# A change to a kernel

A Trainium2 kernel in Tile for eight cores. Each change is traced through the code before it is run; then its result is given, and at the end why.

## The inputs

From the reference program:

~~~python
D_MODEL = 2048
BATCH = 1
SEQ = 512
DEPTH = 1
D_MIX = D_MODEL
NSA_WIDTH = D_MIX // 2
NSA_HEAD_DIM = 64
NSA_HEADS = NSA_WIDTH // NSA_HEAD_DIM
NSA_KV_HEADS = 4
NSA_GROUP = NSA_HEADS // NSA_KV_HEADS
NSA_KV_WIDTH = NSA_KV_HEADS * NSA_HEAD_DIM
CMP_BLOCK = 32
CMP_STRIDE = 16
CMP_HIDDEN = 4 * NSA_HEAD_DIM
SEL_BLOCK = 64
SEL_TOP = 8
SEL_BONUS = 1.0e4
WINDOW = 512
Q_BLOCK = 128
HGRN_WIDTH = D_MIX - NSA_WIDTH
HGRN_HEAD_DIM = 128
HGRN_HEADS = HGRN_WIDTH // HGRN_HEAD_DIM
HGRN_CHUNK = 64
EPS = 1e-6
NEG_INF = -1e30
IN_SPLITS = [NSA_WIDTH] + [NSA_KV_WIDTH] * 6 + [3 * NSA_HEADS, NSA_WIDTH] + [HGRN_WIDTH] * 4
D_IN = sum(IN_SPLITS)
kernel_name = "hymba_nsa_hgrn2_layer"
_drawn_inputs = setup_float32
def setup_float32(seed: int = 0) -> dict:
    key = jax.random.key(0)
    ks = jax.random.split(key, 16)
    nrm = lambda k, shape, s: jax.random.normal(k, shape, dtype=jnp.float32) * s
    gain = lambda k, shape: 1.0 + nrm(k, shape, 0.02)
    return {
        "x": nrm(ks[0], (BATCH, SEQ, D_MODEL), 1.0),
        "norm_in": gain(ks[1], (DEPTH, D_MODEL)),
        "w_in": nrm(ks[2], (DEPTH, D_MODEL, D_IN), D_MODEL ** -0.5),
        "cmp_pe_k": nrm(ks[3], (DEPTH, CMP_BLOCK, NSA_HEAD_DIM), 0.1),
        "cmp_w1_k": nrm(ks[4], (DEPTH, CMP_BLOCK * NSA_HEAD_DIM, CMP_HIDDEN), (CMP_BLOCK * NSA_HEAD_DIM) ** -0.5),
        "cmp_w2_k": nrm(ks[5], (DEPTH, CMP_HIDDEN, NSA_HEAD_DIM), CMP_HIDDEN ** -0.5),
        "cmp_pe_v": nrm(ks[6], (DEPTH, CMP_BLOCK, NSA_HEAD_DIM), 0.1),
        "cmp_w1_v": nrm(ks[7], (DEPTH, CMP_BLOCK * NSA_HEAD_DIM, CMP_HIDDEN), (CMP_BLOCK * NSA_HEAD_DIM) ** -0.5),
        "cmp_w2_v": nrm(ks[8], (DEPTH, CMP_HIDDEN, NSA_HEAD_DIM), CMP_HIDDEN ** -0.5),
        "lower_bounds": nrm(ks[9], (DEPTH + 1, HGRN_WIDTH), 0.1),
        "nsa_out_norm": gain(ks[10], (DEPTH, NSA_WIDTH)),
        "hgrn_out_norm": gain(ks[11], (DEPTH, HGRN_WIDTH)),
        "w_out": nrm(ks[12], (DEPTH, D_MIX, D_MODEL), D_MIX ** -0.5),
        "final_norm": gain(ks[13], (D_MODEL,)),
    }
def setup_float32(seed=0):
    import zlib
    import numpy as np
    out = dict(_drawn_inputs(seed))
    spreads = {}
    factors = {'norm_in': 2.769,
     'cmp_pe_k': 8.0,
     'nsa_out_norm': 32.608,
     'hgrn_out_norm': 31.459,
     'final_norm': 7.692,
     'cmp_pe_v': 4.57}
    for name, (base, spread) in spreads.items():
        noise = np.random.default_rng([zlib.crc32(name.encode()), seed]).standard_normal(out[name].shape)
        drawn = base * np.exp(spread * noise) if base else spread * noise
        out[name] = __import__('jax').numpy.asarray(drawn.astype(out[name].dtype))
    for name, factor in factors.items():
        out[name] = (out[name] * factor).astype(out[name].dtype)
    return out
def setup_inputs():
    return {k: jnp.asarray(v).astype(jnp.bfloat16) for k, v in setup_float32(0).items()}
~~~

## The kernel

This version passes the check below. Parts that the changes do not touch are left out, as marked.

~~~python
import numpy as np
import ml_dtypes
import concourse.bass as bass
from concourse import mybir
BF = mybir.dt.bfloat16
F32 = mybir.dt.float32
ACT = mybir.ActivationFunctionType
ALU = mybir.AluOpType
AX = mybir.AxisListType
S = 512
D = 2048
NT = 4
NK = 16
NEG = -1e30
EPS = 1e-6
def input_shard_spec():
    return {}
def _consts():
    p = np.arange(128)[:, None]
    f = np.arange(128)[None, :]
    ident = (p == f).astype(np.float32)
# ... lines 22 to 34 left out
    for l in range(7):
        L = 1 << l
        same = (p // (2 * L)) == (f // (2 * L))
# ... lines 38 to 67 left out
def kernel(tc, ins, outs):
# ... lines 69 to 72 left out
    sp = nc.sync
# ... lines 74 to 81 left out
    with tc.sbuf_pool(name="sb", bufs=1) as sb, tc.sbuf_pool(name="wk", bufs=3) as wk, \
            tc.psum_pool(name="ps", bufs=1) as ps:
        NB = {"mm": 3, "st": 2, "ob": 2, "pm": 1}
        def bank(tag="mm", dt=F32):
            return ps.tile([128, 512 if dt == F32 else 1024], dt, name=tag, tag=tag, bufs=NB[tag])
        mhalf = sb.tile([128, 8], F32, name="mhalf")
        nc.gpsimd.memset(mhalf[:], -0.5)
        def rpow(dst, src):
            nc.gpsimd.tensor_tensor(dst, src, mhalf[:, 0:src.shape[1]], op=ALU.pow)
        identt = sb.tile([128, 128], BF, name="identt")
        ident = identt[:]
        sp.dma_start(out=ident, in_=idram[:, :])
# ... lines 94 to 97 left out
        sp.dma_start(out=grow[0:16, :], in_=ins["norm_in"][0].rearrange("(k p) -> k p", p=128))
# ... lines 99 to 109 left out
        wT1 = sb.tile([128, NK, 128], BF, name="wT1")
        wT2 = sb.tile([128, NK, 128], BF, name="wT2")
        wT3 = sb.tile([128, NK, 128], BF, name="wT3")
        wT4 = sb.tile([128, NK, 128], BF, name="wT4")
# ... lines 114 to 126 left out
        sp.dma_start(out=maug[:].rearrange("p i c -> p (i c)"), in_=sdram[bass.ds(pid, 1), :].to_broadcast([128, NT * 64]))
        maug4 = maug[:].rearrange("p i (h c) -> p i h c", h=2)
        kaug = [sb.tile([128, 512], BF, name=f"kaug{b}") for b in range(2)]
        kcaug = sb.tile([128, 128], BF, name="kcaug")
        nc.gpsimd.memset(kcaug[0:64, :], 0.0)
        sp.dma_start(out=kaug[0][64:72, :], in_=adram[:, 0:512])
        sp.dma_start(out=kaug[1][64:72, :], in_=adram[:, 512:1024])
        sp.dma_start(out=kcaug[64:72, :], in_=adram[:, 1024:1152])
# ... lines 135 to 137 left out
        sp.dma_start(out=cp[:], in_=cdram[:, :])
# ... lines 139 to 148 left out
        sp.dma_start(out=w1[:, 0], in_=ins["cmp_w1_k"][0].rearrange("(k p) c -> p k c", p=128))
        sp.dma_start(out=w1[:, 1], in_=ins["cmp_w1_v"][0].rearrange("(k p) c -> p k c", p=128))
        w2 = sb.tile([128, 2, 128], BF, name="w2")
        sp.dma_start(out=w2[:, :, 0:64], in_=ins["cmp_w2_k"][0].rearrange("(k p) c -> p k c", p=128))
        sp.dma_start(out=w2[:, :, 64:128], in_=ins["cmp_w2_v"][0].rearrange("(k p) c -> p k c", p=128))
        wload(wN2, 0, pid * 128 + 5680, 128)
        wload(wN2, 128, pid * 128 + 6704, 128)
        wo = sb.tile([128, NK, 256], BF, name="wo")
# ... lines 157 to 160 left out
        xres = sb.tile([128, NT, 256], BF, name="xres")
        sp.dma_start(out=xres[:], in_=x2[:, :, bass.ds(pid * 256, 256)])
        fbc = sb.tile([128, 256], BF, name="fbc")
        sp.dma_start(out=fbc[:], in_=ins["final_norm"][None, bass.ds(pid * 256, 256)].to_broadcast([128, 256]))
# ... lines 165 to 168 left out
        pr = bank("pm", BF)
        nc.tensor.transpose(pr[:, 0:128], rows[:], ident)
# ... lines 171 to 173 left out
        nc.vector.tensor_tensor(dl[:], cols[:, 96:97], cols[:, 97:98], op=ALU.subtract)
        ogn = sb.tile([128, 2], F32, name="ogn")
        nc.vector.tensor_copy(ogn[:], cols[:, 98:100])
        thl = sb.tile([128, 1], F32, name="thl")
        nc.scalar.activation(thl[:], dl[:], ACT.Tanh, scale=0.5)
        fB = sb.tile([128, 1], F32, name="fB")
        fA = sb.tile([128, 1], F32, name="fA")
        fnB = sb.tile([128, 1], F32, name="fnB")
        nc.vector.tensor_scalar(fB[:], thl[:], -0.25, 0.25, op0=ALU.mult, op1=ALU.add)
        nc.vector.tensor_scalar(fA[:], fB[:], -1.0, 1.0, op0=ALU.mult, op1=ALU.add)
        nc.vector.tensor_scalar(fnB[:], fB[:], -1.0, None, op0=ALU.mult)
        hT = sb.tile([128, NK, S], BF, name="hT", tag="hT")
        bf_ = bank()
        ss2 = sb.tile([128, NT, 2], F32, name="ss2")
        def transpose_x(i):
            ti = slice(i * 128, (i + 1) * 128)
            for g in range(2):
                pt = bank("st" if g else "mm", BF)
                for k in range(8):
                    kk = 8 * g + k
                    nc.tensor.transpose(pt[:, k * 128:(k + 1) * 128], xt[:, i, kk * 128:(kk + 1) * 128], ident)
                nd = 4 if g else 8
                nc.vector.tensor_tensor(hT[:, 8 * g:8 * g + nd, ti], pt[:, 0:nd * 128].rearrange("p (k t) -> p k t", t=128),
                                        gcol[:, 8 * g:8 * g + nd, :].to_broadcast([128, nd, 128]), op=ALU.mult)
                for k in range(nd, 8):
                    nc.scalar.activation(hT[:, 8 * g + k, ti], pt[:, k * 128:(k + 1) * 128], ACT.Copy,
                                         scale=gcol[:, 8 * g + k, :])
            for g in range(2):
                jk = wk.tile([128, 1024], BF, name="junk", tag="junk", bufs=2)
                nc.scalar.activation(jk[:], xt[:, i, g * 1024:(g + 1) * 1024], ACT.Square, accum_out=ss2[:, i, g:g + 1])
        def first(i):
# ... lines 205 to 244 stand in the diff
            qb = sb.tile([128, S], BF, name=f"qb{l}")
            if 0 < l < 7:
                nc.gpsimd.memset(kb[:], 0.0)
            if l < 7:
# ... lines 249 to 321 stand in the diff
            n = (i + 1) * 128
            lg = bank("st")
            nc.tensor.matmul(lg[:, 0:n], lhsT=qaug[h][0:66, ti], rhs=kaug[a][0:66, 0:n], start=True, stop=False)
            nc.tensor.matmul(lg[:, i * 128:n], lhsT=ident, rhs=m1, start=False, stop=True)
            nc.vector.tensor_reduce(nm[:, i, h, a:a + 1], lg[:, 0:n], axis=AX.X, op=ALU.max)
        A7, A8, AM = {}, {}, {}
        def cross7(c):
            bk = bank("st")
            nc.tensor.matmul(bk[:, 0:128], lhsT=Ks[7][:, (c - 1) * 128:c * 128], rhs=Qs[7][:, c * 128:(c + 1) * 128], start=True, stop=True)
            A7[c] = sb.tile([128, 128], BF, name=f"a7{c}")
            nc.scalar.activation(A7[c][:], bk[:, 0:128], ACT.Copy)
        def cross8(s):
            bk = bank("st")
            nc.tensor.matmul(bk[:, 0:256], lhsT=Ks[8][:, s * 128:(s + 1) * 128], rhs=Qs[8][:, 256:512], start=True, stop=True)
            A8[s] = sb.tile([128, 256], BF, name=f"a8{s}")
            nc.scalar.activation(A8[s][:], bk[:, 0:256], ACT.Copy)
        def within(c, g):
            cs = slice(c * 128, (c + 1) * 128)
            if g == 0:
                AM[c] = sb.tile([128, 8, 128], BF, name=f"am{c}")
            bk = bank("st")
            for l4 in range(4):
                l = g * 4 + l4
                kk = Ks[0] if l == 7 else Ks[l]
                qq = qhb if l == 7 else Qs[l]
# ... lines 347 to 354 stand in the diff
                                 rhs=kcv[a][:, 2 * j:2 * j + 481:16], start=(j == 0), stop=(j == NK - 1))
            for j in range(NK):
                nc.tensor.matmul(hid[:, o + 31:o + 32], lhsT=w1[:, a, j, hh * 128:(hh + 1) * 128],
# ... lines 358 to 364 stand in the diff
            u2 = sb.tile([128, 4, 31], F32, name="u2")
            nc.vector.tensor_tensor(u2[:], u[:], u[:], op=ALU.mult)
            nc.vector.tensor_scalar(u2[:], u2[:], 0.044715, 1.0, op0=ALU.mult, op1=ALU.add)
            nc.vector.tensor_tensor(u2[:], u2[:], u[:], op=ALU.mult)
            nc.scalar.activation(u2[:], u2[:], ACT.Tanh, scale=0.7978845608028654)
            nc.vector.scalar_tensor_tensor(ge[:, :, 0:31], u2[:], 1.0, u[:], op0=ALU.add, op1=ALU.mult)
        ge = sb.tile([128, 4, 128], BF, name="ge")
        nc.gpsimd.memset(ge[:], 0.0)
        vcaug = sb.tile([128, 65], BF, name="vcaug")
        def kvcompressed():
            kcp = bank("pm")
            for hh in range(2):
                nc.tensor.matmul(kcp[:, 0:31], lhsT=w2[:, hh, :], rhs=ge[:, hh, 0:31], start=(hh == 0), stop=(hh == 1))
            nc.vector.tensor_scalar(kcaug[0:64, 0:31], kcp[0:64, 0:31], 0.5, None, op0=ALU.mult)
            vcp = bank("pm")
            for hh in range(2):
                nc.tensor.matmul(vcp[:, 0:64], lhsT=ge[:, 2 + hh, :], rhs=w2[:, hh, 64:128], start=(hh == 0), stop=(hh == 1))
            nc.vector.tensor_scalar(vcaug[:, 0:64], vcp[:, 0:64], 0.5, None, op0=ALU.mult)
            nc.gpsimd.memset(vcaug[:, 64:65], 1.0)
        vaug = [sb.tile([128, NT, 65], BF, name=f"vaug{a}") for a in range(2)]
        for a in range(2):
            nc.gpsimd.memset(vaug[a][:, :, 64:65], 1.0)
        sza = sb.tile([128, NT, 128], F32, name="sza")
        gt = sb.tile([128, NT, 6], F32, name="gt")
        szh = sb.tile([128, NT, 128], F32, name="szh")
        vh = sb.tile([128, NT, 128], BF, name="vh")
        def silu(dst, src, i):
            tz = wk.tile([128, 128], F32, name="tz", tag="tz")
            nc.scalar.activation(tz[:], src, ACT.Tanh, scale=hrstd[:, i:i + 1])
            nc.vector.scalar_tensor_tensor(dst, tz[:], 1.0, src, op0=ALU.add, op1=ALU.mult)
        def rowmax_c():
            lgc = bank("st")
            for i in range(NT):
                for h in range(2):
                    o = (i * 2 + h) * 32
                    nc.tensor.matmul(lgc[:, o:o + 32], lhsT=qaug[h][0:66, i * 128:(i + 1) * 128], rhs=kcaug[0:66, 0:32],
                                     start=True, stop=False)
                    nc.tensor.matmul(lgc[:, o:o + 32], lhsT=ident, rhs=mc1[:, i, :], start=False, stop=True)
# ... lines 403 to 410 left out
        def natural1(i):
            b = bank()
            for k in range(NK):
                nc.tensor.matmul(b[:, 0:262], lhsT=hT[:, k, i * 128:(i + 1) * 128], rhs=wN1[:, k, :],
                                 start=(k == 0), stop=(k == NK - 1))
                if k % 4 == 3 and k < NK - 1:
                    yield
            for a in range(2):
                nc.scalar.activation(vaug[a][:, i, 0:64], b[:, 64 * a:64 * a + 64], ACT.Copy, scale=rstd[:, i:i + 1])
            nc.scalar.activation(gt[:, i, :], b[:, 128:134], ACT.Tanh, scale=hrstd[:, i:i + 1])
            nc.vector.tensor_scalar(gt[:, i, :], gt[:, i, :], 0.5, 0.5, op0=ALU.mult, op1=ALU.add)
            silu(sza[:, i, :], b[:, 134:262], i)
            yield
        mixT = [sb.tile([128, 2, 128], BF, name=f"mixT{i}") for i in range(NT)]
        mall = sb.tile([128, NT, 8, 256], BF, name="mall", tag="w1")
        yall = sb.tile([128, NT, 8, 258], BF, name="yall", tag="xt")
        out2 = outs[0][0].rearrange("(i p) d -> p i d", p=128)
        mxs = {}
        def natural2(i):
            b = bank()
            for k in range(NK):
                nc.tensor.matmul(b[:, 0:256], lhsT=hT[:, k, i * 128:(i + 1) * 128], rhs=wN2[:, k, :],
                                 start=(k == 0), stop=(k == NK - 1))
                if k % 4 == 3 and k < NK - 1:
                    yield
            nc.scalar.activation(vh[:, i, :], b[:, 0:128], ACT.Copy, scale=rstd[:, i:i + 1])
            silu(szh[:, i, :], b[:, 128:256], i)
            yield
        def normscale(ss_, i, q):
            n = ss_.shape[1]
            st = wk.tile([128, 2], F32, name="st", tag="st")
            nc.vector.tensor_scalar(st[:, 0:n], ss_, nrA[:, i, q:q + 1], nrA[:, i, 2:3], op0=ALU.mult, op1=ALU.add)
            rpow(st[:, 0:n], st[:, 0:n])
            return st
        def hgrn(c):
            ob = bank("ob")
            mms = [(AM[c][:, l, :], vh[:, c, :]) for l in range(8)]
            if c in A7:
                mms.append((A7[c][:], vh[:, c - 1, :]))
            if c >= 2:
                for s in range(2):
                    mms.append((A8[s][:, (c - 2) * 128:(c - 1) * 128], vh[:, s, :]))
            for q, (l_, r_) in enumerate(mms):
                nc.tensor.matmul(ob[:, 0:128], lhsT=l_, rhs=r_, start=(q == 0), stop=(q == len(mms) - 1))
            sq = wk.tile([128, 128], F32, name="sq", tag="sq")
            s1 = wk.tile([128, 1], F32, name="s1", tag="s1")
            nc.scalar.activation(sq[:], ob[:, 0:128], ACT.Square, accum_out=s1[:])
            oz = wk.tile([128, 128], F32, name="ozh", tag="ozh")
            nc.vector.tensor_tensor(oz[:], ob[:, 0:128], szh[:, c, :], op=ALU.mult)
            st = normscale(s1[:], c, 1)
# ... lines 461 to 477 stand in the diff
                    nc.tensor.matmul(st[:, h * 128:(h + 1) * 128], lhsT=ident, rhs=mc2[:, ti], start=False, stop=True)
                n = 256
            else:
                h, a = u // 2, u % 2
                for j in range(i + 1):
                    nc.tensor.matmul(st[:, j * 128:(j + 1) * 128], lhsT=kaug[a][0:72, j * 128:(j + 1) * 128],
                                     rhs=qaug[h][0:72, ti], start=True, stop=(j < i))
# ... lines 485 to 493 stand in the diff
            if u == 4:
                for h in range(2):
                    nc.tensor.matmul(o3[:, h, 0, :], lhsT=pT[:, h * 128:(h + 1) * 128], rhs=vcaug[:], start=True, stop=True)
            else:
                h, a = u // 2, u % 2
                for j in range(i + 1):
                    nc.tensor.matmul(o3[:, h, 1 + a, :], lhsT=pT[:, j * 128:(j + 1) * 128], rhs=vaug[a][:, j, :],
                                     start=(j == 0), stop=(j == i))
        def combine(i):
            o3 = obs[i][:, 0:390].rearrange("p (b d) -> p b d", b=6)
            sc6 = wk.tile([128, 6, 1], F32, name="sc6", tag="sc6")
            nc.vector.tensor_scalar(sc6[:], o3[:, :, 64:65], 1e-30, None, op0=ALU.max)
            nc.vector.reciprocal(sc6[:], sc6[:])
            nc.vector.tensor_tensor(sc6[:, :, 0], sc6[:, :, 0], gt[:, i, :], op=ALU.mult)
            o6 = wk.tile([128, 6, 64], F32, name="o6", tag="o6")
            nc.vector.tensor_tensor(o6[:], o3[:, :, 0:64], sc6[:].to_broadcast([128, 6, 64]), op=ALU.mult)
            o6 = o6[:].rearrange("p (h b) d -> p h b d", h=2)
            oc = wk.tile([128, 2, 64], F32, name="oc", tag="oc")
            nc.vector.tensor_tensor(oc[:], o6[:, :, 0, :], o6[:, :, 1, :], op=ALU.add)
            nc.vector.tensor_tensor(oc[:], oc[:], o6[:, :, 2, :], op=ALU.add)
            sq = wk.tile([128, 128], F32, name="sq", tag="sq")
            s2 = wk.tile([128, 2], F32, name="s2", tag="s2")
            for h in range(2):
                nc.scalar.activation(sq[:, h * 64:(h + 1) * 64], oc[:, h, :], ACT.Square, accum_out=s2[:, h:h + 1])
            oz = wk.tile([128, 2, 64], F32, name="oza", tag="oza")
            nc.gpsimd.tensor_tensor(oz[:], oc[:], sza[:, i, :].rearrange("p (h d) -> p h d", h=2), op=ALU.mult)
            st = normscale(s2[:], i, 0)
            mx = wk.tile([128, 128], BF, name="mxa", tag="mxa", bufs=4)
# ... lines 522 to 631 stand in the diff
~~~

## The check

Each version is built for the chip and then run in the instruction-level simulator with its race detector on. The run must end, and the outputs must be finite and agree with the reference within bounds. A version can fail by a data race, a semaphore race, a deadlock, NaN or inf, wrong values, a read of memory that it has not written, or a refusal by the build. The simulator fills memory that was never written with NaN and refuses most reads of bytes that still belong to an earlier tile. Tile gives a tile its slot at its first write; tiles of one tag take their slots in the order in which the code first writes them, while other ready work may be reordered; a deadlock over slots is found when the kernel is built.

## Change 1, to the kernel above

~~~diff
--- before.py
+++ after.py
@@ -205,40 +205,36 @@
             ti = slice(i * 128, (i + 1) * 128)
             for k in range(NK):
                 nc.tensor.matmul(bf_[:, ti], lhsT=wT5[:, k, :], rhs=hT[:, k, ti], start=(k == 0), stop=(k == NK - 1))
-        order_ = tc.manual_schedule(engines={mybir.EngineType.PE})
-        order_.__enter__()
-        transpose_x(0)
-        transpose_x(1)
-        first(0)
-        transpose_x(2)
-        first(1)
-        transpose_x(3)
-        first(2)
-        first(3)
         ss = sb.tile([128, NT], F32, name="ss")
-        nc.vector.tensor_tensor(ss[:], ss2[:, :, 0], ss2[:, :, 1], op=ALU.add)
         rstd = sb.tile([128, NT], F32, name="rstd")
-        nc.vector.tensor_scalar(rstd[:], ss[:], 1.0 / D, EPS, op0=ALU.mult, op1=ALU.add)
         nrA = sb.tile([128, NT, 3], F32, name="nrA")
-        for q, w in enumerate((4.0 / 64, 4.0 / 128, 4.0 * EPS)):
-            nc.vector.tensor_scalar(nrA[:, :, q], rstd[:], w, None, op0=ALU.mult)
-        rpow(rstd[:], rstd[:])
         hrstd = sb.tile([128, NT], F32, name="hrstd")
-        nc.vector.tensor_scalar(hrstd[:], rstd[:], 0.5, None, op0=ALU.mult)
         rh = sb.tile([128, 2, NT], BF, name="rh")
-        nc.vector.tensor_copy(rh[:, 0, :], rstd[:])
-        nc.vector.tensor_tensor(rh[:, 1, :], rstd[:], rh[:, 0, :], op=ALU.subtract)
-        def projT(w):
+        rbc = sb.tile([128, S], F32, name="rbc")
+        def statistics():
+            nc.vector.tensor_tensor(ss[:], ss2[:, :, 0], ss2[:, :, 1], op=ALU.add)
+            nc.vector.tensor_scalar(rstd[:], ss[:], 1.0 / D, EPS, op0=ALU.mult, op1=ALU.add)
+            for q, w in enumerate((4.0 / 64, 4.0 / 128, 4.0 * EPS)):
+                nc.vector.tensor_scalar(nrA[:, :, q], rstd[:], w, None, op0=ALU.mult)
+            rpow(rstd[:], rstd[:])
+            nc.vector.tensor_scalar(hrstd[:], rstd[:], 0.5, None, op0=ALU.mult)
+            nc.vector.tensor_copy(rh[:, 0, :], rstd[:])
+            nc.vector.tensor_tensor(rh[:, 1, :], rstd[:], rh[:, 0, :], op=ALU.subtract)
+        def broadcast_rstd():
+            rb = bank("pm")
+            for i in range(NT):
+                for q in range(2):
+                    nc.tensor.matmul(rb[:, i * 128:(i + 1) * 128], lhsT=rh[:, q, i:i + 1].to_broadcast([128, 128]),
+                                     rhs=ident, start=(q == 0), stop=(q == 1))
+            nc.vector.tensor_copy(rbc[:], rb[:])
+        def projT(w, evac):
             b = bank()
             for k in range(NK):
                 nc.tensor.matmul(b[:], lhsT=w[:, k, :], rhs=hT[:, k, :], start=(k == 0), stop=(k == NK - 1))
-            return b
-        def projN(w, n, i):
-            b = bank()
-            for k in range(NK):
-                nc.tensor.matmul(b[:, 0:n], lhsT=hT[:, k, i * 128:(i + 1) * 128], rhs=w[:, k, :],
-                                 start=(k == 0), stop=(k == NK - 1))
-            return b
+                if k % 4 == 3 and k < NK - 1:
+                    yield
+            evac(b)
+            yield
         Ks, Qs = [], []
         for l in range(9):
             kb = sb.tile([128, S], BF, name=f"kb{l}")
@@ -249,73 +245,65 @@
                 nc.gpsimd.memset(qb[:], 0.0)
             Ks.append(kb)
             Qs.append(qb)
-        bq = projT(wT4)
-        rb = bank("pm")
-        for i in range(NT):
-            for q in range(2):
-                nc.tensor.matmul(rb[:, i * 128:(i + 1) * 128], lhsT=rh[:, q, i:i + 1].to_broadcast([128, 128]),
-                                 rhs=ident, start=(q == 0), stop=(q == 1))
-        rbc = sb.tile([128, S], F32, name="rbc")
-        nc.vector.tensor_copy(rbc[:], rb[:])
-        b = bf_
         fz = sb.tile([128, S], F32, name="fz")
-        nc.vector.tensor_tensor(fz[:], b[:], rbc[:], op=ALU.mult)
         th = sb.tile([128, S], F32, name="th")
-        nc.scalar.activation(th[:], fz[:], ACT.Tanh, scale=0.5)
         ff = sb.tile([128, S], F32, name="ff")
-        nc.vector.tensor_scalar(ff[:], th[:], fB[:], fA[:], op0=ALU.mult, op1=ALU.add)
         KS = sb.tile([128, S], F32, name="KS")
-        nc.gpsimd.tensor_scalar(KS[:], th[:], fnB[:], fB[:], op0=ALU.mult, op1=ALU.add)
-        b = bq
         qh = sb.tile([128, S], F32, name="qh")
-        nc.vector.tensor_tensor(qh[:], b[:], rbc[:], op=ALU.mult)
         QP = sb.tile([128, S], F32, name="QP")
-        nc.vector.tensor_tensor(QP[:], qh[:], ff[:], op=ALU.mult)
         qhb = sb.tile([128, S], BF, name="qhb")
-        nc.scalar.activation(qhb[:], qh[:], ACT.Copy)
-        b = projT(wT2)
-        for a in range(2):
-            nc.vector.tensor_tensor(kaug[a][0:64, :], b[64 * a:64 * a + 64, :], rbc[64 * a:64 * a + 64, :], op=ALU.mult)
-        b = projT(wT3)
+        def evac_f():
+            nc.vector.tensor_tensor(fz[:], bf_[:], rbc[:], op=ALU.mult)
+            nc.scalar.activation(th[:], fz[:], ACT.Tanh, scale=0.5)
+            nc.vector.tensor_scalar(ff[:], th[:], fB[:], fA[:], op0=ALU.mult, op1=ALU.add)
+            nc.gpsimd.tensor_scalar(KS[:], th[:], fnB[:], fB[:], op0=ALU.mult, op1=ALU.add)
+        def evac_q(b):
+            nc.vector.tensor_tensor(qh[:], b[:], rbc[:], op=ALU.mult)
+            nc.vector.tensor_tensor(QP[:], qh[:], ff[:], op=ALU.mult)
+            nc.scalar.activation(qhb[:], qh[:], ACT.Copy)
+            doubling()
+        def evac_k(b):
+            for a in range(2):
+                nc.vector.tensor_tensor(kaug[a][0:64, :], b[64 * a:64 * a + 64, :], rbc[64 * a:64 * a + 64, :], op=ALU.mult)
         qaug = [sb.tile([128, S], BF, name=f"qaug{h}") for h in range(2)]
-        for h in range(2):
-            nc.vector.scalar_tensor_tensor(qaug[h][0:64, :], b[64 * h:64 * h + 64, :], 0.125,
-                                           rbc[64 * h:64 * h + 64, :], op0=ALU.mult, op1=ALU.mult)
+        def evac_qa(b):
+            for h in range(2):
+                nc.vector.scalar_tensor_tensor(qaug[h][0:64, :], b[64 * h:64 * h + 64, :], 0.125,
+                                               rbc[64 * h:64 * h + 64, :], op0=ALU.mult, op1=ALU.mult)
         def augrows(nr):
             pm = bank("pm", BF)
             for i in range(NT):
                 nc.tensor.transpose(pm[0:64, i * 128:(i + 1) * 128], maug[:, i, :], ident)
             for h in range(2):
                 nc.vector.tensor_copy(qaug[h][64:64 + nr, :], pm[32 * h:32 * h + nr, 0:512])
-        augrows(2)
         kcv = [sb.tile([128, S], BF, name=f"kcv{b}") for b in range(2)]
-        b = projT(wT1)
-        for a in range(2):
-            src = b[64 * a:64 * a + 64, :]
-            r = rbc[64 * a:64 * a + 64, :]
-            nc.vector.tensor_tensor(kcv[a][0:64, :], src, r, op=ALU.mult)
-            nc.gpsimd.tensor_copy(kcv[a][64:128, 0:511], kcv[a][0:64, 1:512])
-        T = ff
-        for l in range(9):
-            L = 1 << l
-            nb = S // (2 * L)
-            q3 = QP[:].rearrange("p (b h t) -> p b h t", h=2, t=L)
-            k3 = KS[:].rearrange("p (b h t) -> p b h t", h=2, t=L)
-            qd = Qs[l][:].rearrange("p (b h t) -> p b h t", h=2, t=L)
-            kd = Ks[l][:].rearrange("p (b h t) -> p b h t", h=2, t=L)
-            nc.scalar.activation(qd[:, :, 1, :], q3[:, :, 1, :], ACT.Copy)
-            if l == 0:
-                nc.scalar.activation(Ks[0][:], KS[:], ACT.Copy)
-            else:
-                nc.scalar.activation(kd[:, :, 0, :], k3[:, :, 0, :], ACT.Copy)
-            if l == 8:
-                break
-            t3 = T[:, 0:2 * nb].rearrange("p (b h) -> p b h", h=2)
-            nc.vector.tensor_tensor(q3[:, :, 1, :], q3[:, :, 1, :], t3[:, :, 0:1].to_broadcast([128, nb, L]), op=ALU.mult)
-            nc.gpsimd.tensor_tensor(k3[:, :, 0, :], k3[:, :, 0, :], t3[:, :, 1:2].to_broadcast([128, nb, L]), op=ALU.mult)
-            T2 = sb.tile([128, nb], F32, name=f"T{l}")
-            nc.vector.tensor_tensor(T2[:], t3[:, :, 0], t3[:, :, 1], op=ALU.mult)
-            T = T2
+        def evac_c(b):
+            for a in range(2):
+                src = b[64 * a:64 * a + 64, :]
+                nc.vector.tensor_tensor(kcv[a][0:64, :], src, rbc[64 * a:64 * a + 64, :], op=ALU.mult)
+                nc.gpsimd.tensor_copy(kcv[a][64:128, 0:511], kcv[a][0:64, 1:512])
+        def doubling():
+            T = ff
+            for l in range(9):
+                L = 1 << l
+                nb = S // (2 * L)
+                q3 = QP[:].rearrange("p (b h t) -> p b h t", h=2, t=L)
+                k3 = KS[:].rearrange("p (b h t) -> p b h t", h=2, t=L)
+                qd = Qs[l][:].rearrange("p (b h t) -> p b h t", h=2, t=L)
+                kd = Ks[l][:].rearrange("p (b h t) -> p b h t", h=2, t=L)
+                nc.scalar.activation(qd[:, :, 1, :], q3[:, :, 1, :], ACT.Copy)
+                if l == 0:
+                    nc.scalar.activation(Ks[0][:], KS[:], ACT.Copy)
+                else:
+                    nc.scalar.activation(kd[:, :, 0, :], k3[:, :, 0, :], ACT.Copy)
+                if l == 8:
+                    break
+                t3 = T[:, 0:2 * nb].rearrange("p (b h) -> p b h", h=2)
+                nc.vector.tensor_tensor(q3[:, :, 1, :], q3[:, :, 1, :], t3[:, :, 0:1].to_broadcast([128, nb, L]), op=ALU.mult)
+                nc.gpsimd.tensor_tensor(k3[:, :, 0, :], k3[:, :, 0, :], t3[:, :, 1:2].to_broadcast([128, nb, L]), op=ALU.mult)
+                T2 = sb.tile([128, nb], F32, name=f"T{l}")
+                nc.vector.tensor_tensor(T2[:], t3[:, :, 0], t3[:, :, 1], op=ALU.mult)
+                T = T2
         nm = sb.tile([128, NT, 2, 3], F32, name="nm")
         def rowmax(i, h, a):
             ti = slice(i * 128, (i + 1) * 128)
@@ -347,8 +335,11 @@
                 nc.tensor.matmul(bk[:, l4 * 128:(l4 + 1) * 128], lhsT=kk[:, cs], rhs=qq[:, cs], start=True, stop=True)
             nc.vector.tensor_tensor(AM[c][:, g * 4:(g + 1) * 4, :], bk[:].rearrange("p (l t) -> p l t", l=4),
                                     hm[:, g * 4:(g + 1) * 4, :], op=ALU.mult)
-        hid = bank("ob")
+        hids = []
         def compress(a, hh):
+            if not hids:
+                hids.append(bank("ob"))
+            hid = hids[0]
             o = (a * 2 + hh) * 32
             for j in range(NK):
                 nc.tensor.matmul(hid[:, o:o + 31], lhsT=w1[:, a, j, hh * 128:(hh + 1) * 128],
@@ -358,7 +349,7 @@
                                  rhs=cols[:, 32 + 32 * a + j:32 + 32 * a + j + 1], start=(j == 0), stop=(j == NK - 1))
         def gelu():
             hb = sb.tile([128, 4, 1], F32, name="hb")
-            hid3 = hid[:, 0:128].rearrange("p (a n) -> p a n", a=4)
+            hid3 = hids[0][:, 0:128].rearrange("p (a n) -> p a n", a=4)
             nc.vector.tensor_copy(hb[:], hid3[:, :, 31:32])
             u = sb.tile([128, 4, 31], F32, name="u")
             nc.vector.tensor_tensor(u[:], hid3[:, :, 0:31], hb[:].to_broadcast([128, 4, 31]), op=ALU.add)
@@ -461,17 +452,19 @@
             mx = wk.tile([128, 128], BF, name="mxh", tag="mxh", bufs=4)
             nc.scalar.activation(mx[:], oz[:], ACT.Copy, scale=st[:, 0:1])
             mxs[(c, 1)] = mx
-            yield
-        def mixT_of(i, kind):
+        def mixed(i):
             pm = bank("pm", BF)
-            nc.tensor.transpose(pm[:, 0:128], mxs[(i, kind)][:], ident)
-            nc.vector.tensor_scalar(mixT[i][:, kind, :], pm[:, 0:128], ogn[:, kind:kind + 1], None, op0=ALU.mult)
-        nu = [0]
+            for kind in range(2):
+                nc.tensor.transpose(pm[:, kind * 128:(kind + 1) * 128], mxs[(i, kind)][:], ident)
+            nc.vector.tensor_tensor(mixT[i][:], pm[:, 0:256].rearrange("p (a t) -> p a t", a=2),
+                                    ogn[:].rearrange("p (a o) -> p a o", o=1).to_broadcast([128, 2, 128]), op=ALU.mult)
+            inc = cc.remote_dma_broadcast_einops(mall[:, i], mixT[i][:].rearrange("p a t -> p (a t)"),
+                                                 remote_sem=cc.sems[i], repeat="R p f -> S p R f")
+            cc.wait_inc(cc.sems[i], inc, acquire=[mall[:, i]])
         def scores(i, u):
             ti = slice(i * 128, (i + 1) * 128)
             n = (i + 1) * 128
-            nu[0] += 1
-            st = bank("st" if nu[0] % 2 else "mm")
+            st = bank("st")
             if u == 4:
                 for h in range(2):
                     nc.tensor.matmul(st[:, h * 128:(h + 1) * 128], lhsT=kcaug[0:72, :], rhs=qaug[h][0:72, ti], start=True, stop=False)
@@ -485,9 +478,10 @@
                 nc.tensor.matmul(st[:, i * 128:n], lhsT=ident, rhs=m2, start=False, stop=True)
             pT = wk.tile([128, 512], BF, name="pT", tag="pT", bufs=4)
             nc.scalar.activation(pT[:, 0:n], st[:, 0:n], ACT.Exp)
-            return pT
-        obs = {}
-        def values(i, u, pT):
+            pTs[(i, u)] = pT
+        obs, pTs = {}, {}
+        def values(i, u):
+            pT = pTs[(i, u)]
             if i not in obs:
                 obs[i] = bank("ob")
             o3 = obs[i][:, 0:390].rearrange("p (h b d) -> p h b d", h=2, b=3)
@@ -522,110 +516,166 @@
             nc.vector.tensor_tensor(mx[:].rearrange("p (h d) -> p h d", h=2), oz[:],
                                     st[:].rearrange("p (h o) -> p h o", o=1).to_broadcast([128, 2, 64]), op=ALU.mult)
             mxs[(i, 0)] = mx
-        def chain(*gens):
-            for g in gens:
-                yield from g
-        flow = [None]
-        def fill(n):
-            for _ in range(n):
-                next(flow[0], None)
-        def drain(g):
-            for _ in g:
-                pass
-        flow[0] = chain(*[natural1(i) for i in range(NT)], *[natural2(i) for i in range(NT)])
-        PU = [(i, h, a) for i in range(NT) for h in range(2) for a in range(2)]
-        for q in range(6):
-            rowmax(*PU[q])
-            fill(1)
+        def project(i):
+            b = bank()
+            nc.tensor.matmul(b[:, 0:256], lhsT=ident, rhs=xres[:, i, :], start=True, stop=False)
+            for k in range(NK):
+                r, a = k // 2, k % 2
+                nc.tensor.matmul(b[:, 0:256], lhsT=mall[:, i, r, a * 128:(a + 1) * 128], rhs=wo[:, k, :],
+                                 start=False, stop=(k == NK - 1))
+                if k % 4 == 3 and k < NK - 1:
+                    yield
+            ys = wk.tile([128, 258], BF, name="ys", tag="ys", bufs=4)
+            sfp = wk.tile([128, 1], F32, name="sfp", tag="sfp", bufs=2)
+            jy = wk.tile([128, 256], BF, name="jy", tag="jy", bufs=2)
+            nc.scalar.activation(jy[:], b[:, 0:256], ACT.Square, accum_out=sfp[:])
+            nc.vector.tensor_tensor(ys[:, 0:256], b[:, 0:256], fbc[:], op=ALU.mult)
+            nc.vector.tensor_copy(ys[:, 256:257], sfp[:])
+            nc.vector.tensor_tensor(ys[:, 257:258], sfp[:], ys[:, 256:257], op=ALU.subtract)
+            inc = cc.remote_dma_broadcast_einops(yall[:, i], ys[:], remote_sem=cc.sems[4 + i],
+                                                 repeat="R p f -> S p R f")
+            cc.wait_inc(cc.sems[4 + i], inc, acquire=[yall[:, i]])
+            yield
+        def finish(i):
+            sf = wk.tile([128, 1], F32, name="sf", tag="sf")
+            nc.vector.tensor_reduce(sf[:], yall[:, i, :, 256:258], axis=AX.XY, op=ALU.add)
+            nc.vector.tensor_scalar(sf[:], sf[:], 1.0 / D, EPS, op0=ALU.mult, op1=ALU.add)
+            rpow(sf[:], sf[:])
+            of = wk.tile([128, 8, 256], BF, name="of", tag="of", bufs=2)
+            nc.vector.tensor_scalar(of[:], yall[:, i, :, 0:256], sf[:], None, op0=ALU.mult)
+            sp.dma_start(out=out2[:, i, :], in_=of[:].rearrange("p r c -> p (r c)"))
+        T, names = {}, []
+        def task(key, fn, pe, deps=(), post=(), bank=None, frees=None, at=0.0, lat=0.15):
+            T[key] = dict(fn=fn, pe=pe, deps=list(deps), post=list(post), bank=bank, frees=frees, at=at, lat=lat)
+            names.append(key)
+        def chunks(key, gen, pe, deps=(), post=(), at=0.0, n=4):
+            for c in range(n):
+                last = c == n - 1
+                task((key, c) if not last else key, lambda: next(gen), pe,
+                     deps=deps if c == 0 else [(key, c - 1)], post=post if last else (), bank="mm" if c == 0 else None,
+                     frees=(key, 0) if last else None, at=at, lat=0.15 if last else 0.0)
+        XAT = [6.3, 7.9, 12.4, 14.0]
+        for i in range(NT):
+            task(("tr", i), lambda i=i: transpose_x(i), 1.7 if i < 2 else 1.2, post=[("ACT", 1.1), ("DVE", 1.6)],
+                 at=XAT[i], bank="tr", frees=("tr", i))
+            task(("f", i), lambda i=i: first(i), 1.5 if i < 2 else 1.1, deps=[("tr", i)], at=10.8)
+        task("stat", statistics, 0.0, deps=[("tr", i) for i in range(NT)], post=[("ACT", 2.0), ("DVE", 0.4), ("Pool", 1.0), ("DVE", 0.3)])
+        task("rb", broadcast_rstd, 0.45, deps=["stat"], post=[("DVE", 0.6)], bank="pm", frees="rb")
+        task("evf", evac_f, 0.0, deps=["rb"] + [("f", i) for i in range(NT)], post=[("DVE", 0.6), ("ACT", 0.5), ("DVE", 0.4)])
+        chunks("Tq", projT(wT4, evac_q), 1.07, deps=[("f", 3)], post=[("DVE", 1.2)], at=17.0)
+        T["Tq"]["deps"].append("evf")
+        task("dbl", lambda: None, 0.0, deps=["Tq"], post=[("x", 13.0)])
+        chunks("Tk", projT(wT2, evac_k), 1.07, deps=[("f", 3)], post=[("DVE", 1.2)], at=19.9)
+        T["Tk"]["deps"].append("rb")
+        chunks("Tqa", projT(wT3, evac_qa), 1.07, deps=[("f", 3)], post=[("DVE", 1.2)], at=22.8)
+        T["Tqa"]["deps"].append("rb")
+        task("aug2", lambda: augrows(2), 0.3, at=23.2, post=[("DVE", 0.7)], bank="pm", frees="aug2")
+        chunks("Tc", projT(wT1, evac_c), 1.07, deps=[("f", 3)], post=[("DVE", 1.2), ("Pool", 1.1)], at=26.2)
+        T["Tc"]["deps"].append("rb")
+        for i in range(NT):
+            for h in range(2):
+                for a in range(2):
+                    task(("pu", i, h, a), lambda i=i, h=h, a=a: rowmax(i, h, a), 0.066 * (i + 2), deps=["Tk", "Tqa", "aug2"],
+                         post=[("DVE", 0.06 + 0.134 * (i + 1))], bank="st", frees=("pu", i, h, a), at=27.8)
         for q in range(4):
-            compress(q // 2, q % 2)
-            rowmax(*PU[6 + q])
-        gelu()
-        for q in range(10, 16):
-            rowmax(*PU[q])
-            fill(1)
-        kvcompressed()
-        HS = [lambda: cross7(1), lambda: cross7(3), lambda: cross8(0), lambda: cross8(1)]
-        HS += [lambda c=c, g=g: within(c, g) for c in range(NT) for g in range(2)]
-        for q in range(4):
-            HS[q]()
-            fill(1)
-        rowmax_c()
-        for q in range(4, 8):
-            HS[q]()
-            fill(1)
-        augrows(8)
-        for q in range(8, 12):
-            HS[q]()
-            fill(1)
-        order_.__exit__(None, None, None)
+            task(("cmp", q), lambda q=q: compress(q // 2, q % 2), 0.85, deps=["Tc"], at=37.5 if q < 2 else 40.7,
+                 bank="ob" if q == 0 else None)
+        task("gelu", gelu, 0.0, deps=[("cmp", q) for q in range(4)], post=[("DVE", 0.9), ("ACT", 0.25), ("DVE", 0.3)], frees=("cmp", 0))
+        task("kvc", kvcompressed, 0.14, deps=["gelu"], at=41.0, post=[("DVE", 0.3)], bank="pm", frees="kvc")
+        task("lgc", rowmax_c, 0.42, deps=["kvc", "aug2"] + [("pu", i, h, a) for i in range(NT) for h in range(2) for a in range(2)],
+             post=[("DVE", 0.9)], bank="st", frees="lgc")
+        task("aug8", lambda: augrows(8), 0.3, deps=["lgc"], post=[("DVE", 0.7)], bank="pm", frees="aug8")
+        for c in (1, 3):
+            task(("x7", c), lambda c=c: cross7(c), 0.07, deps=["dbl"], post=[("ACT", 0.26)], bank="st", frees=("x7", c))
+        for q in range(2):
+            task(("x8", q), lambda q=q: cross8(q), 0.13, deps=["dbl"], post=[("ACT", 0.35)], bank="st", frees=("x8", q))
+        for c in range(NT):
+            for g in range(2):
+                task(("am", c, g), lambda c=c, g=g: within(c, g), 0.27, deps=["dbl"], post=[("DVE", 0.6)], bank="st", frees=("am", c, g))
+        for i in range(NT):
+            chunks(("n1", i), natural1(i), 0.54, deps=["stat", ("f", 3)], post=[("ACT", 0.8), ("DVE", 0.2)], at=34.2)
+            chunks(("n2", i), natural2(i), 0.53, deps=["stat", ("f", 3)], post=[("ACT", 0.5), ("DVE", 0.2)], at=46.9)
+        for i in range(NT):
+            d = [("am", i, 0), ("am", i, 1), ("n2", i)]
+            if i in (1, 3):
+                d += [("x7", i), ("n2", i - 1)]
+            if i >= 2:
+                d += [("x8", 0), ("x8", 1), ("n2", 0), ("n2", 1)]
+            task(("hg", i), lambda i=i: hgrn(i), 0.066 * (8 + (i % 2) + 2 * (i >= 2)), deps=d,
+                 post=[("ACT", 0.25), ("DVE", 0.3), ("Pool", 0.6), ("ACT", 0.25)], bank="ob", frees=("hg", i), lat=0.5)
+            for u in (4, 0, 1, 2, 3):
+                task(("S", i, u), lambda i=i, u=u: scores(i, u), 0.27 if u == 4 else 0.066 * (i + 2), deps=["aug8"],
+                     post=[("ACT", 0.26 if u == 4 else 0.06 + 0.105 * (i + 1))], bank="st", frees=("S", i, u), lat=0.25)
+                task(("V", i, u), lambda i=i, u=u: values(i, u), 0.07 if u == 4 else 0.035 * (i + 1),
+                     deps=[("S", i, u)] + ([("V", i, 4)] if u != 4 else []) + [("n1", j) for j in range(i + 1)],
+                     bank="ob" if u == 4 else None, lat=0.1)
+            task(("cb", i), lambda i=i: combine(i), 0.0, deps=[("V", i, u) for u in range(5)],
+                 post=[("DVE", 1.2), ("ACT", 0.5), ("DVE", 0.1), ("Pool", 0.7), ("DVE", 0.2)], frees=("V", i, 4), lat=0.8)
+            task(("mx", i), lambda i=i: mixed(i), 0.14, deps=[("cb", i), ("hg", i)], post=[("DVE", 0.3), ("x", 0.5), ("DMA", 1.5), ("x", 1.9)],
+                 bank="pm", frees=("mx", i))
+            chunks(("pj", i), project(i), 0.53, deps=[("mx", i)], at=50.8,
+                   post=[("ACT", 0.4), ("DVE", 0.2), ("x", 0.6), ("DMA", 1.5), ("x", 1.9)])
+            task(("fin", i), lambda i=i: finish(i), 0.0, deps=[("pj", i)], post=[("DVE", 0.2), ("Pool", 0.5), ("DVE", 0.7)])
+        FREE_AT = {"tr": 2, "st": 2, "mm": 3, "ob": 2, "pm": 1}
+        HOLD = {"tr": 0, "rb": 0, "S": 0, "V": 0, "pj": 1, "mx": 0, "hg": 1, "pu": 0, "am": 0, "n1": 1, "n2": 1, "gelu": 0}
+        rank = {}
+        for k in reversed(names):
+            pass
+        def weight(k):
+            t = T[k]
+            return t["pe"] + t["lat"] * (1 + len(t["post"])) + sum(d for _, d in t["post"])
+        succ = {k: [] for k in T}
+        for k in T:
+            for d in T[k]["deps"]:
+                succ[d].append(k)
+        def get_rank(k):
+            if k not in rank:
+                rank[k] = weight(k) + max([get_rank(n) for n in succ[k]], default=0.0)
+            return rank[k]
+        order = []
+        free = {k: [0.0] * n for k, n in FREE_AT.items()}
+        held, done, eng = {}, {}, {}
+        t = 0.0
+        todo = list(names)
+        while todo:
+            best = None
+            for k in todo:
+                x = T[k]
+                if any(d not in done for d in x["deps"]):
+                    continue
+                r = max([x["at"]] + [done[d] for d in x["deps"]])
+                if x["bank"]:
+                    if not free[x["bank"]]:
+                        continue
+                    r = max(r, min(free[x["bank"]]))
+                c = (max(r, t), -get_rank(k))
+                if best is None or c < best[0]:
+                    best = (c, k)
+            (start, _), k = best
+            x = T[k]
+            todo.remove(k)
+            if x["bank"]:
+                free[x["bank"]].remove(min(free[x["bank"]]))
+                held[k] = x["bank"]
+            if x["pe"]:
+                t = start + x["pe"]
+            e = start + x["pe"]
+            rel = None
+            for n, (g, d) in enumerate(x["post"]):
+                s0 = e + x["lat"]
+                if g != "x":
+                    s0 = max(s0, eng.get(g, 0.0))
+                    eng[g] = s0 + d
+                e = s0 + d
+                if n == HOLD.get(k[0] if isinstance(k, tuple) else k, 0) or (rel is None and n == len(x["post"]) - 1):
+                    rel = e if rel is None else rel
+            if isinstance(k, tuple) and k[0] in ("n1", "n2") or k in ("Tq", "Tk", "Tqa", "Tc"):
+                rel = e
+            done[k] = e + x["lat"]
+            if x["frees"] is not None:
+                free[held.pop(x["frees"])].append((e if rel is None else rel) + 0.1)
+            order.append((start, k))
         with tc.collective(replica_groups=GRP, shared_outs=[mall[:], yall[:]], sems=8) as cc, \
                 tc.manual_schedule(engines={mybir.EngineType.PE, mybir.EngineType.Pool}):
-            def gather_mixed(i):
-                inc = cc.remote_dma_broadcast_einops(mall[:, i], mixT[i][:].rearrange("p a t -> p (a t)"),
-                                                     remote_sem=cc.sems[i], repeat="R p f -> S p R f")
-                cc.wait_inc(cc.sems[i], inc, acquire=[mall[:, i]])
-            def project(i):
-                b = bank()
-                nc.tensor.matmul(b[:, 0:256], lhsT=ident, rhs=xres[:, i, :], start=True, stop=False)
-                for k in range(NK):
-                    r, a = k // 2, k % 2
-                    nc.tensor.matmul(b[:, 0:256], lhsT=mall[:, i, r, a * 128:(a + 1) * 128], rhs=wo[:, k, :],
-                                     start=False, stop=(k == NK - 1))
-                    if k % 4 == 3 and k < NK - 1:
-                        yield
-                ys = wk.tile([128, 258], BF, name="ys", tag="ys", bufs=4)
-                sfp = wk.tile([128, 1], F32, name="sfp", tag="sfp", bufs=2)
-                jy = wk.tile([128, 256], BF, name="jy", tag="jy", bufs=2)
-                nc.scalar.activation(jy[:], b[:, 0:256], ACT.Square, accum_out=sfp[:])
-                nc.vector.tensor_tensor(ys[:, 0:256], b[:, 0:256], fbc[:], op=ALU.mult)
-                nc.vector.tensor_copy(ys[:, 256:257], sfp[:])
-                nc.vector.tensor_tensor(ys[:, 257:258], sfp[:], ys[:, 256:257], op=ALU.subtract)
-                yss[i] = ys
-                yield
-            yss = {}
-            def send_y(i):
-                inc = cc.remote_dma_broadcast_einops(yall[:, i], yss[i][:], remote_sem=cc.sems[4 + i],
-                                                     repeat="R p f -> S p R f")
-                cc.wait_inc(cc.sems[4 + i], inc, acquire=[yall[:, i]])
-            def finish(i):
-                sf = wk.tile([128, 1], F32, name="sf", tag="sf")
-                nc.vector.tensor_reduce(sf[:], yall[:, i, :, 256:258], axis=AX.XY, op=ALU.add)
-                nc.vector.tensor_scalar(sf[:], sf[:], 1.0 / D, EPS, op0=ALU.mult, op1=ALU.add)
-                rpow(sf[:], sf[:])
-                of = wk.tile([128, 8, 256], BF, name="of", tag="of", bufs=2)
-                nc.vector.tensor_scalar(of[:], yall[:, i, :, 0:256], sf[:], None, op0=ALU.mult)
-                sp.dma_start(out=out2[:, i, :], in_=of[:].rearrange("p r c -> p (r c)"))
-            def proj_send(i):
-                yield from project(i)
-                send_y(i)
-            flow[0] = chain(flow[0], hgrn(0), hgrn(1), hgrn(2), hgrn(3), proj_send(0), proj_send(1))
-            UNITS = [(i, u) for i in range(NT) for u in (4, 0, 1, 2, 3)]
-            FILL = [1] * 20
-            after = {9: [lambda: mixT_of(0, 0), lambda: mixT_of(0, 1), lambda: gather_mixed(0)],
-                     14: [lambda: mixT_of(1, 0), lambda: mixT_of(1, 1), lambda: gather_mixed(1)],
-                     19: [lambda: mixT_of(2, 0), lambda: mixT_of(2, 1), lambda: gather_mixed(2)]}
-            pend = []
-            for q, (i, u) in enumerate(UNITS):
-                pend.append((i, u, scores(i, u)))
-                fill(FILL[q])
-                if len(pend) > 2:
-                    pi, pu, pT = pend.pop(0)
-                    values(pi, pu, pT)
-                    if pu == 3:
-                        combine(pi)
-                for f in after.get(q, []):
-                    f()
-            for pi, pu, pT in pend:
-                values(pi, pu, pT)
-            combine(3)
-            drain(flow[0])
-            mixT_of(3, 1)
-            mixT_of(3, 0)
-            gather_mixed(3)
-            drain(proj_send(2))
-            finish(0)
-            finish(1)
-            drain(proj_send(3))
-            finish(2)
-            finish(3)
+            for _, k in order:
+                T[k]["fn"]()
~~~

### Trace

1. Hunks in order.
 - Hunk 1: straight-line PE ordering goes. `statistics`, `broadcast_rstd` (one `pm` bank) and the generator `projT(w, evac)` (one `mm` bank) replace it.
 - Hunk 2: evacuations and the doubling loop become functions (`evac_f`, `evac_q`, `evac_k`, `evac_qa`, `evac_c`, `doubling`).
 - Hunks 3 and 4: `hid` becomes lazy through `hids` (tag `ob`).
 - Hunk 5: `hgrn` is no longer a generator; `mixed(i)` uses one `pm` bank and sends into `mall[:, i]` on `cc.sems[i]`; `scores` always takes an `st` bank.
 - Hunk 6: `scores` stores `pT` (tag `pT`, `bufs=4`) in `pTs`; `values` reads it there.
 - Hunk 7: a list scheduler over tasks decides the emission order. Everything is emitted inside the collective, with manual schedules for PE and Pool.

2. Generators. `projT` yields after k = 3, 7, 11 and once after `evac(b)`, which is four `next` calls. `chunks` makes four tasks per generator. `natural1`, `natural2` and `project` also yield four times. Each `lambda: next(gen)` closes over the `gen` of its own `chunks` call, so no mix-up occurs.

3. Is `bf_`, an `mm` bank that the scheduler does not model, a deadlock? `FREE_AT` gives `mm` three, while `bf_` holds one until `evac_f`. The front is run by hand.
 - `tr0` starts at 6.3, `tr1` at 8.0, `f0` at 11.15, `tr2` at 12.65, `f1` at 13.85, `tr3` at 15.35, `f2` at 17.0.
 - `stat` and `f3` tie at 19.7. `stat` has the higher rank and goes first; it is done at 24.15. `f3` is done at 20.95.
 - The first three `Tq` chunks start at 20.95, 22.02 and 23.09, so t = 24.16.
 - `rb` is now ready, with rank about 39.8 against 33.7 for the first `Tk` chunk, so `rb` is next.
 - The first `Tk` chunk starts at 24.61. `evf` is emitted at 25.68, before the first `Tqa` chunk.

 At most `bf_`, `Tq` and `Tk` are open before `evac_f` is emitted, and `rb` precedes any fourth opening on PE. Three slots suffice.

4. `transpose_x` takes one `mm` and one `st` bank. Both are evacuated inside the same call, so the next holder waits only for earlier work. `bf_` is first written after the banks of `tr0` and `tr1`, giving it the third `mm` slot; `tr2` reuses the first.

5. `hids`: only `("cmp", 0)` carries `bank="ob"`, but any `compress` could create the bank. `q` = 0 and 1 share `at=37.5`, dependencies and rank, and the strict `c < best[0]` keeps the earlier name, so `q` = 0 comes first. `gelu` depends on all four and frees it.

6. Values before reads. `evf` depends on `rb` and all four `f`; `Tq` depends on `evf`, so `QP` sees `ff`, and `KS` is written before `doubling`. `Tk`, `Tqa` and `Tc` depend on `rb`, which writes `rbc`. `pu` waits for `Tk`, `Tqa` and `aug2`. `lgc` waits for every `pu` and for `kvc`; `aug8` follows `lgc`. `hg` lists its `am`, `x7`, `x8` and `n2`. No read precedes its writer here.

7. `mixed` multiplies a [128, 2, 128] view of PSUM by a broadcast of `ogn` on the Vector engine. Only one of its tensor inputs is in PSUM, within the Trainium skill's PSUM rule of at most one. The two transposes cover disjoint columns, 256 bf16 elements in one bank.

8. Now `pT`. `wk.tile([128, 512], BF, name="pT", tag="pT", bufs=4)` allows four live tiles. It is written by the Exp in `scores(i, u)` and last read by the matmuls of `values(i, u)`. The task for `S` declares only `bank="st"`; `FREE_AT` has no entry for `pT`. Can five score units be emitted before any values unit that releases one?

9. All twenty `S` tasks have the single dependency `deps=["aug8"]` and `at=0.0`. Every `S` frees its own bank entry at once in the model, so whenever one is eligible all remaining ones are, with the same start `max(r, t)`. Among them only `-get_rank(k)` decides, whatever the times are.

10. Ranks. `cb`, `mx`, `pj` and `fin` have the same weights for every i, so C stands for the rank of `cb`.
 - `V(3,0..3)`: 0.14 + 0.1 = 0.24, so C + 0.24.
 - `V(3,4)`: 0.07 + 0.1 = 0.17, and its successors include those, so C + 0.41.
 - `S(3,0..3)`: 0.33 + 0.25·2 + 0.48 = 1.31, so C + 1.55.
 - `S(3,4)`: 0.27 + 0.50 + 0.26 = 1.03, so C + 1.44.
 - `S(2,4)`: 1.03 + 0.17 + 0.205, so C + 1.405. `S(2,0)`: 1.139 + 0.205, so C + 1.344. The units of i = 1 and 0 are lower.

 The `S` order therefore begins S(3,0), S(3,1), S(3,2), S(3,3), S(3,4), although the loop names u = 4 first.

11. May a `V` come in between? `V(3,0)` has `([("V", i, 4)] if u != 4 else [])`, so it needs `V(3,4)`, which needs `S(3,4)`. Every unit of another i scores after `S(3,4)`. Hence no `values` call is emitted before the fifth `scores` call. Other tasks between them release no `pT`.

12. Slots by hand. The Exp of S(3,0) takes slot 0, S(3,1) slot 1, S(3,2) slot 2, S(3,3) slot 3. The Exp of S(3,4) needs a fifth slot, which comes only with the release of one of those four. Each is released by its own `values(3, u)`, emitted after `values(3, 4)`. The manual schedule for PE keeps that order, and `values(3, 4)` has `lhsT=pT[:, h * 128:(h + 1) * 128]` from the fifth tile. So Exp(3,4) waits for V(3,0..3), these wait behind V(3,4) on PE, and V(3,4) waits for Exp(3,4). The cycle closes.

13. Could reordering open it? ACT is not under the manual schedule, but tiles of one tag are first written in code order, so S(3,4) cannot take an earlier slot. PE order is fixed. Nothing else reads `pT`.

14. The other moved place: `mall` uses tag `w1` and `yall` tag `xt`, and the collective naming them in `shared_outs` is now entered before `compress` reads `w1` and `transpose_x` reads `xt`. The Trainium skill does not say what entry does with those tiles, so nothing is built on this.

15. Weighing. Step 3's suspicion closes by the rank of `rb`. Steps 8 to 13 give a slot cycle that does not depend on timing and that the build would meet while scheduling, before any value is computed. A deadlock over the four `pT` slots is expected.

Verdict before the run: it deadlocks (chance of passing: 4 in 100).

### Result

The version deadlocked.

~~~text
concourse.bass_interp.DeadlockException: Deadlock detected!
Tile pT_1037 (needed by I-1038, InstActivation from kernel.py::480) is waiting for a slot of tag 'pT' (without tag= or offset=, a tile's tag is its name) of pool 'wk' (bufs=4); all of that tag's slots are held by pT_1006, pT_1022, pT_982, pT_990.
Tile st_1055 (needed by I-1056, InstMatmult from kernel.py::470) is waiting for a slot of tag 'st' (without tag= or offset=, a tile's tag is its name) of pool 'ps' (bufs=2); all of that tag's slots are held by st_1032, st_1044.
If the tiles on a line above must be live at the same time, raise bufs= for their tag or give some of them another tag.
Core 0, ins I-1050, InstActivation from kernel.py::480 deadlocked waiting for instruction I-1038, InstActivation from kernel.py::480 to start in instruction I-1050
Core 0, ins I-1057, InstMatmult from kernel.py::471 deadlocked waiting for instruction I-1056, InstMatmult from kernel.py::470 to start in instruction I-1057
Core 0, ins I-1058, InstMatmult from kernel.py::470 deadlocked waiting for instruction I-1057, InstMatmult from kernel.py::471 to start in instruction I-1058
Core 0, ins I-1059, InstMatmult from kernel.py::471 deadlocked waiting for instruction I-1058, InstMatmult from kernel.py::470 to start in instruction I-1059
Core 0, ins I-1059, InstMatmult from kernel.py::471 deadlocked waiting for instruction I-1057, InstMatmult from kernel.py::471 to start in instruction I-1059
Core 0, ins I-1061, InstActivation from kernel.py::480 deadlocked waiting for instruction I-1059, InstMatmult from kernel.py::471 to complete in instruction I-1061
Core 0, ins I-1061, InstActivation from kernel.py::480 deadlocked waiting for instruction I-1057, InstMatmult from kernel.py::471 to complete in instruction I-1061
Core 0, ins I-1061, InstActivation from kernel.py::480 deadlocked waiting for instruction I-1050, InstActivation from kernel.py::480 to start in instruction I-1061
[cut]
~~~

## Trying a fix

Steps 8 to 13 found this fault: pT_1037 is the fifth pT tile, for S(3,4), and pT_982, pT_990, pT_1006 and pT_1022 are those of S(3,0) to S(3,3). The st_1055 line follows from it. The scheduler needs a bound of four open score units that cannot strand V(3,4).

~~~diff
--- before.py
+++ after.py
@@ -638,9 +638,11 @@
         t = 0.0
         todo = list(names)
+        UNITS = [(i, u) for i in range(NT) for u in (4, 0, 1, 2, 3)]
+        gate = {("S",) + UNITS[q]: ("V",) + UNITS[q - 4] for q in range(4, len(UNITS))}
         while todo:
             best = None
             for k in todo:
                 x = T[k]
-                if any(d not in done for d in x["deps"]):
+                if any(d not in done for d in x["deps"]) or (k in gate and gate[k] not in done):
                     continue
                 r = max([x["at"]] + [done[d] for d in x["deps"]])
~~~

Each S with index q in UNITS is emitted after V of index q - 4, so each residue class modulo 4 holds at most one live pT, four in all. The gate stays out of deps and ranks, so the order before aug8, with bf_ open, is unchanged. V(i,4) opens its ob bank in order of i, so the two ob entries cannot strand a unit. The risk left is a second fault in the collective, now entered earlier with mall and yall on older tags. Chance of passing: 80 in 100.

The patched version passed the check.

The run bears out that the `pT` cycle was the fault and that no second one stops this version in the check; the patched version was not run on a chip. The patch cures the fault: each Exp beyond the fourth waits only for `values` calls emitted earlier. It gives up the rank order among scores, so row 3 no longer goes first. Another way might be to let the scheduler count `pT` as a second resource, taken by `scores` and freed by `values`, with `bufs` above 4; a task holds only one `bank` so far.

## Why change 1 failed

Deciding rule, from the message: a tile of a tag with `bufs=4` waits for a release while four others hold its slots. Manual order on PE turns that wait into a cycle when every release is emitted behind a reader of the waiting tile.

In the first kernel `pend` protected these lines: `len(pend) > 2` popped the oldest unit in order, so at most three tiles were pending at once.

On a chip. The build stops while the instructions are being ordered, so no program exists and nothing reaches a chip.

The trace in hindsight. Right, and by the real cause. Steps 8 to 12 decided it: no `pT` count in the scheduler, rank putting S(3,4) fifth, and the `V(3,4)` dependency.

Step 10 is false in "The units of i = 1 and 0 are lower": S(1,4) is 1.03 + 0.17 + 0.17, so C + 1.37, above S(2,0) at C + 1.344. That puts S(1,4) seventh, as the `u == 4` lines of I-1056 to I-1059 suggest. The first five places stand.

Recounted and true: 1.55, 1.44 and 1.405 of step 10. Nothing was built on step 14, and it named no fault; the patched version has the same collective entry and passes in the simulator.

To carry over. When a build-time scheduler reorders producers and consumers, check that every tag with limited `bufs` is bounded by its resource model or its dependencies, and rank the producers by hand to see whether one more than `bufs` can be emitted before the first release. If it can, ask whether something, such as a fixed engine order or a dependency, holds every such release behind work that waits for the extra tile: only then is the wait a deadlock.
